# A change to a kernel

A Trainium2 kernel in raw Bass. Each change is traced through the code before it is run; then its result is given, and at the end why.

## The inputs

From the reference program:

~~~python
D_MODEL = 1024
BATCH = 1
SEQ = 256
DEPTH = 2
N_A = DEPTH // 2
N_B = DEPTH - N_A
HEAD_DIM = 64
CHUNK = 128
N_SG = 12
SG_WIDTH = N_SG * HEAD_DIM
DIL_PAIRS = ((128, 1), (512, 4), (2048, 16))
HEADS_PER_DIL = 4
N_DIL_HEADS = HEADS_PER_DIL * len(DIL_PAIRS)
DIL_Q_WIDTH = N_DIL_HEADS * HEAD_DIM
DIL_OUT_WIDTH = HEADS_PER_DIL * HEAD_DIM
N_MEM = 256
MEM_HEADS = 4
MEM_WIDTH = MEM_HEADS * HEAD_DIM
N_EXPERTS = 16
N_EXPERT_GROUPS = 4
EXPERTS_PER_GROUP = N_EXPERTS // N_EXPERT_GROUPS
TOP_K = 2
D_EXPERT = 1024
MOE_BLOCK = 128
ALPHA = (2 * DEPTH) ** 0.25
BETA = (8 * DEPTH) ** -0.25
LN_EPS = 1e-5
ATT_SCALE = 1.0 / math.sqrt(HEAD_DIM)
RET_HEADS = 8
RET_DK = 64
RET_DV = 128
RET_CHUNK = 128
RET_THETA = 10000.0
DSA_HEADS = 8
DSA_DIM = 64
ROT_DIM = DSA_DIM // 4
ROPE_THETA = 500000.0
IDX_HEADS = 4
IDX_DIM = 64
TOPK_MAX = 256
Q_BLOCK = 128
RWKV_HEADS = 8
RWKV_DIM = 64
DECAY_LORA = 64
AAA_LORA = 64
GATE_LORA = 128
RWKV_GN_EPS = 64e-5
D_FF = 2816
RMS_EPS = 1e-6
def setup_inputs(seed=0):
    out = dict(first_inputs(seed))
    for name, value in second_inputs(seed + 1).items():
        if name != "x":
            out[name + "_2"] = value
    return out
def setup_inputs(seed=0):
    import zlib
    import numpy as np
    out = dict(_drawn_inputs(seed))
    spreads = {}
    factors = {'sg_ln_g': 7.659,
     'sg_ln_b': 3.231,
     'norm_ffa_2': 2.7,
     'rwkv_w2_2': 8.0,
     'rwkv_a0_2': 2.848,
     'rwkv_k_k_2': 26.378,
     'rwkv_k_a_2': 5.21,
     'rwkv_ln_w_2': 16.819,
     'rwkv_ln_b_2': 23.986,
     'norm_ffb_2': 4.198,
     'norm_final_2': 22.842}
    for name, (base, spread) in spreads.items():
        noise = np.random.default_rng([zlib.crc32(name.encode()), seed]).standard_normal(out[name].shape)
        drawn = base * np.exp(spread * noise) if base else spread * noise
        out[name] = __import__('jax').numpy.asarray(drawn.astype(out[name].dtype))
    for name, factor in factors.items():
        out[name] = (out[name] * factor).astype(out[name].dtype)
    return out
~~~

## The kernel

This version passes the check below. Parts that the changes do not touch are left out, as marked.

~~~python
from contextlib import ExitStack
import math
import numpy as np
import concourse.bass as bass
from concourse import mybir
F32 = mybir.dt.float32
F32R = mybir.dt.float32r
I32 = mybir.dt.int32
ALU = mybir.AluOpType
ACT = mybir.ActivationFunctionType
AX = mybir.AxisListType
P = 128
D = 1024
KC = D // P
SEQ = 256
T = SEQ // P
# ... lines 17 to 37 left out
SCALE = 1.0 / math.sqrt(HD)
# ... lines 39 to 45 left out
BANKS = 4
BLK = 256
# ... lines 48 to 136 left out
    def next(self, k=1):
        self.n += k
        return self.value(self.n)
# ... lines 140 to 144 left out
    def take(self):
        place, turn = self.n % self.size, self.n // self.size
        self.n += 1
        return place, turn
# ... lines 149 to 151 left out
def build(nc, a, out, regions=("A", "moe0", "B", "moe1", "two"), layers_two=LAYERS):
    (c1_at, _), (c2_at, _) = constants()
    NC = max(max(v[1] for v in c1_at.values()), max(v[1] for v in c2_at.values()))
    with ExitStack() as ctx:
        def sb(name, shape, dt=F32):
            return ctx.enter_context(nc.sbuf_tensor(name, shape, dt))
        def sem(name):
            return ctx.enter_context(nc.semaphore(name))
# ... lines 160 to 165 left out
        X = sb("x_tok", [P, T, D])
        XT, XH = sb_twice("x_chan", [P, KC, SEQ])
        H, H_parts = sb_twice("h_tok", [P, T, D])
# ... lines 169 to 172 left out
        ps = ctx.enter_context(nc.psum_tensor("psum", [P, 8, 512], F32))
# ... lines 174 to 197 left out
        ident = tab(c1_at, "ident")
        def stage_semaphores(tag, slots):
            return ([sem(f"piece_full{b}{tag}") for b in range(BANKS)],
                    [sem(f"piece_free{b}{tag}") for b in range(BANKS)],
                    [sem(f"slot_loaded{s}{tag}") for s in range(slots)],
                    sem("acc_full" + tag), sem("acc_free" + tag), sem("slots_used" + tag),
                    sem("vector_to_tensor" + tag), sem("scalar_to_tensor" + tag),
                    sem("vector_to_scalar" + tag), sem("scalar_to_vector" + tag))
        RING_OF = {"A": SLOTS, "moe0": EXPERT_SLOTS, "B": SLOTS, "moe1": EXPERT_SLOTS, "two": RAW}
        SEMS = {r: stage_semaphores("_" + r, slots) for r, slots in RING_OF.items()}
        s_full, s_free, s_slot, s_acc_full, s_acc_free, s_used, s_v2p, s_a2p, s_v2a, s_a2v = SEMS["A"]
        def use(semaphores):
            nonlocal s_full, s_free, s_slot, s_acc_full, s_acc_free, s_used, s_v2p, s_a2p, s_v2a, s_a2v
            s_full, s_free, s_slot, s_acc_full, s_acc_free, s_used, s_v2p, s_a2p, s_v2a, s_a2v = semaphores
        s_aj = sem("sum_job_used")
        s_result = sem("result_in_x")
        s_nb = sem("passes_known")
# ... lines 215 to 220 stand in the diff
        s_load = {n: sem(f"loaded_{n}") for n in
                  ("norms", "x", "mem", "tables1", "tables2", "ident", "sgw", "router", "brouter", "gb", "rows", "lora", "w0")}
        s_out = sem("stored")
        block = ctx.enter_context(nc.Block())
        class Engine:
            def __init__(self, eng, name):
                self.e, self.name = eng, name
                self.jobs, self.pieces = Ring(SLOTS), Ring(BANKS)
                self.c = {k: Counter(s) for k, s in
# ... lines 230 to 236 stand in the diff
                use(SEMS[name])
                self.jobs, self.pieces = Ring(RING_OF[name]), Ring(BANKS)
                self.next_high, self.in_high = 0, {}
                for k in ("acc", "accf", "v2p", "a2p", "v2a", "a2v"):
# ... lines 241 to 294 left out
            def skip(self, k=1):
                self.pieces.n += k
            def take(self):
                return self.pieces.take()[0]
            def filled(self):
                return self.pieces.value((self.pieces.n - 1) // BANKS + 1)
            def emptied(self):
                return self.pieces.value((self.pieces.n - 1) // BANKS + 1)
            def read_out(self, n):
                return self.pieces.value(n // BANKS + 2)
        class Tensor(Engine):
            def pad(self):
                while self.pieces.n % BANKS:
                    b = self.take()
                    self.e.wait_ge(s_free[b], self.emptied())
# ... lines 310 to 312 left out
            def mm(self, *args, **kw):
                return nc.tensor.matmul(*args, **kw)
            def transposes(self, blocks):
                b = self.take()
                self.e.wait_ge(s_free[b], self.emptied())
# ... lines 318 to 325 left out
            def gemm_tok(self, act, kc=KC, n=BLK, col=0, width=None, slot=None, first_inc=None):
# ... lines 327 to 330 left out
                self.e.wait_ge(s_free[b], self.emptied())
# ... lines 332 to 341 left out
            def gemm_chan(self, act, ready=None):
# ... lines 343 to 345 left out
                self.e.wait_ge(s_free[b], self.emptied())
# ... lines 347 to 354 left out
        class Stream(Engine):
# ... lines 356 to 369 left out
            def load(self, src, n, width):
                s, r = self.jobs.take()
                self.wait_slot(() if self.before is None else (EXPERT_SLOTS - SLOTS + s,))
                self.e.dma_start(ring[:, s, :n * width].rearrange("p (k n) -> p k n", n=width),
                                 src.rearrange("(k p) n -> p k n", p=P)).then_inc(s_slot[s], 16)
# ... lines 375 to 388 left out
        class Relay(Engine):
            def freed(self, jobs=1, pieces=1):
                for _ in range(pieces):
                    b, r = self.pieces.take()
                self.e.wait_ge(s_full[b], self.pieces.value(r + 1))
                self.jobs.n += jobs
                self.e.sem_inc(s_used, jobs)
# ... lines 396 to 407 left out
            def sync(self):
                self.e.drain()
# ... lines 410 to 421 left out
        def tiny(*shape):
            size = int(np.prod(shape))
            lo = tiny_at[0]
            tiny_at[0] += size
            assert tiny_at[0] <= 1152
            r = small[:, lo:lo + size]
            if len(shape) == 2:
                r = r.rearrange("p (a b) -> p a b", b=shape[1])
            elif len(shape) == 3:
                r = r.rearrange("p (a b c) -> p a b c", b=shape[1], c=shape[2])
            return r
        lay = Layout()
# ... lines 434 to 441 left out
        lay = Layout(special)
        QT, KT, VV = lay(6, SEQ), lay(6, SEQ), lay(T, SG)
        SBUFF, BIAS = lay(2, T, SEQ), lay(2, T, SEQ)
        lay = Layout(after_mem)
# ... lines 446 to 451 left out
        LSUM, MX, NMX, RCP = (tiny(DIL_HEADS, T) for _ in range(4))
        ST, MVAR, RSTD = tiny(T, 12, 6)[:, :, 0:4, :], tiny(T, 2), tiny(T)
        EPS, LNEPS, READY = tiny(1), tiny(1), tiny(1)
# ... lines 455 to 483 left out
        def copy_channels(en, mine, dst, n_chunks, gain=None, bias=None):
            for i, c in enumerate(range(0, n_chunks, 2)):
# ... lines 486 to 491 left out
                for j in range(m):
                    src, o = ps[:, b, j * SEQ:(j + 1) * SEQ], dst[:, c + j, :]
                    if gain is not None:
                        if mine:
                            last = nc.vector.tensor_scalar(o, src, gain[:, c + j:c + j + 1], bias[:, c + j:c + j + 1],
                                                           ALU.mult, ALU.add)
                        else:
                            last = nc.scalar.activation(o, src, ACT.Identity, scale=gain[:, c + j:c + j + 1],
                                                        bias=bias[:, c + j:c + j + 1])
                    elif mine:
                        last = nc.vector.tensor_copy(o, src)
# ... lines 503 to 513 stand in the diff
                    for j in range(2):
                        c = 2 * i + j
                        last = nc.tensor.transpose(ps[:, b, j * SEQ + t * P:j * SEQ + (t + 1) * P],
                                                   src[:, t, c * P:(c + 1) * P], ident)
                    if t == T - 1:
                        last.then_inc(s_full[b], 1)
            return entry
        def chunk_ready(entry, k):
            if k % 2 == 0:
                pe.e.wait_ge(s_free[(entry + k // 2) % BANKS], pe.read_out(entry + k // 2))
        def pe_scores(heads, q, k, first_inc=None):
            for h in heads:
                b = pe.take()
                pe.e.wait_ge(s_free[b], pe.emptied())
# ... lines 528 to 533 left out
        def v_scores(heads, probs, bias=None):
            for h in heads:
                b = v.take()
                v.e.wait_ge(s_full[b], v.filled())
                if bias is None:
                    nc.vector.tensor_reduce(MX[:, h, :], heads2(b), AX.X, ALU.max)
                    v.sync()
                    nc.vector.tensor_scalar(NMX[:, h, :], MX[:, h, :], -SCALE, None, ALU.mult).then_inc(s_v2a, 1)
                    continue
                more = bias(h)
                if h != heads[0] and h != heads[1]:
                    v.e.wait_ge(s_a2v, v.c["a2v"].next())
# ... lines 546 to 550 left out
                nc.vector.tensor_scalar(NMX[:, h, :], MX[:, h, :], -1.0, None, ALU.mult).then_inc(s_v2a, 1)
            if bias is not None:
                v.e.wait_ge(s_a2v, v.c["a2v"].next(2))
            else:
                for n in range(v.pieces.n - len(heads), v.pieces.n):
                    v.e.wait_ge(s_free[(n) % BANKS], v.read_out(n))
        def s_scores(heads, probs, bias=False):
            for h in heads:
                if bias:
                    s.skip()
                    s.e.wait_ge(s_v2a, s.c["v2a"].next())
                    i = heads.index(h) % 2
                    for t in range(T):
                        last = nc.scalar.activation(probs[:, h, t, :], BUF["scores"][:, i, t, :], ACT.Exp,
                                                    bias=NMX[:, h, t:t + 1], accum_out=LSUM[:, h, t:t + 1])
                    last.then_inc(s_a2v, 1)
                else:
                    b = s.take()
                    s.e.wait_ge(s_full[b], s.filled())
                    s.e.wait_ge(s_v2a, s.c["v2a"].next())
                    for t in range(T):
                        last = nc.scalar.activation(probs[:, h, t, :], ps[:, b, t * SEQ:(t + 1) * SEQ], ACT.Exp,
                                                    bias=NMX[:, h, t:t + 1], scale=SCALE,
                                                    accum_out=LSUM[:, h, t:t + 1])
# ... lines 575 to 582 left out
        def pe_values(heads, probs, val, out_head, first, final, bank0=4):
# ... lines 584 to 589 left out
            def values(h, i, n):
                pe.e.wait_ge(s_free[(n) % BANKS], pe.read_out(n))
# ... lines 592 to 599 left out
            for i, h in enumerate(heads):
                pe.e.wait_ge(s_v2p, pe.c["v2p"].next())
# ... lines 602 to 614 left out
        def v_norm(buf, n, eps, gain=None, bias=None):
# ... lines 616 to 624 left out
            nc.vector.tensor_scalar(RSTD[:, :], MVAR[:, :, 1], eps, None, ALU.add).then_inc(s_v2a, 1)
# ... lines 626 to 628 left out
            v.e.wait_ge(s_a2v, v.c["a2v"].next())
# ... lines 630 to 633 left out
        def s_root(x=None):
            s.e.wait_ge(s_v2a, s.c["v2a"].next())
            x = RSTD[:, :] if x is None else x
            nc.scalar.activation(x, x, ACT.Sqrt).then_inc(s_a2v, 1)
        def v_root_of(t):
            nc.vector.bn_aggr(MVAR[:, t, :], ST[:, t, :, :]).then_inc(s_v2a, 1)
        def s_stds():
            for t in range(T):
                s.e.wait_ge(s_v2a, s.c["v2a"].next())
                nc.scalar.activation(RSTD[:, t:t + 1], MVAR[:, t, 1:2], ACT.Sqrt, bias=LNEPS[:, :]).then_inc(s_a2v, 1)
        def s_root_table():
            nc.scalar.activation(READY[:, :], EPS[:, :], ACT.Sqrt)
        def v_rstd(t):
            v.e.wait_ge(s_a2v, v.c["a2v"].next())
# ... lines 648 to 662 left out
        def s_load_gb(gain, bias, n):
            s.e.wait_ge(s_v2a, s.c["v2a"].next())
            for j, x in enumerate((gain, bias) if bias is not None else (gain,)):
                s.e.dma_start(GB[:, j, 0:n], x.partition_broadcast(P)).then_inc(s_load["gb"], 16)
        def v_gb_free():
            v.sync()
            nc.vector.nop().then_inc(s_v2a, 1)
# ... lines 670 to 697 left out
        def v_add_experts(l):
            for t in range(T):
# ... lines 700 to 707 left out
                nc.vector.bn_aggr(MVAR[:, t, :], ST[:, t, 0:2, :]).then_inc(s_v2a, 1)
# ... lines 709 to 714 left out
        def pe_a():
            pe.e.wait_ge(s_load["ident"], 16)
# ... lines 717 to 720 left out
            pe.e.wait_ge(s_free[(2) % BANKS], pe.read_out(2))
            pe.e.wait_ge(s_free[(3) % BANKS], pe.read_out(3))
            pe.gemm_chan(MEMT)
            pe.gemm_tok(MEMT)
            pe.e.wait_ge(s_free[(6) % BANKS], pe.read_out(6))
            pe.e.wait_ge(s_free[(7) % BANKS], pe.read_out(7))
# ... lines 727 to 735 left out
            pe.e.wait_ge(s_free[(q_piece) % BANKS], pe.read_out(q_piece))
            pe_scores(MH, mem_q, mem_k(0))
            pe.gemm_chan(MEMT)
            pe.e.wait_ge(s_v2p, pe.c["v2p"].next())
            for i in range(3):
                b = pe.take()
                pe.e.wait_ge(s_free[b], pe.emptied())
# ... lines 743 to 748 left out
            pe.e.wait_ge(s_v2p, pe.c["v2p"].next())
# ... lines 750 to 853 left out
        def pe_b():
            pe.stage("B")
            entry = pe_turn_tokens(X)
# ... lines 857 to 859 left out
            for n in range(4):
                pe.e.wait_ge(s_free[(pe.pieces.n - 1 - n) % BANKS], pe.read_out(pe.pieces.n - 1 - n))
# ... lines 862 to 872 left out
        def s_b():
# ... lines 874 to 883 left out
            s.e.wait_ge(s_v2a, s.c["v2a"].next())
            nc.scalar.activation(LSE[:, :, :], LSUM[:, :, :], ACT.Ln).then_inc(s_a2v, 1)
            s.e.wait_ge(s_v2a, s.c["v2a"].next())
            nc.scalar.activation(LW[:, :, :], LSE[:, :, :], ACT.Exp).then_inc(s_a2v, 1)
# ... lines 888 to 892 left out
        def v_b():
# ... lines 894 to 901 left out
            def bias(h):
# ... lines 903 to 910 left out
            nc.vector.nop().then_inc(s_v2a, 1)
            v.e.wait_ge(s_a2v, v.c["a2v"].next())
# ... lines 913 to 921 left out
            last.then_inc(s_v2a, 1)
            v.e.wait_ge(s_a2v, v.c["a2v"].next())
# ... lines 924 to 971 left out
        def pe_moe(l):
            pe.stage(f"moe{l}")
            entry = pe_turn_tokens(X)
# ... lines 975 to 977 left out
            pe.e.wait_ge(s_free[b], pe.emptied())
# ... lines 979 to 990 left out
            pe.e.wait_ge(s_v2p, pe.c["v2p"].next())
            b = pe.take()
            pe.e.wait_ge(s_free[b], pe.emptied())
# ... lines 994 to 1001 left out
            def two_pieces():
                opened = [pe.take() for _ in range(2)]
                for b in opened:
                    pe.e.wait_ge(s_free[b], pe.emptied())
                return opened
            def step(j, opened, act, first=None):
# ... lines 1008 to 1016 left out
                for kk in range(2):
                    for half in range(2):
# ... lines 1019 to 1023 left out
                        if j == 3 and kk == 1:
                            last.then_inc(s_full[opened[half]], 1)
                if j < 3:
                    last.then_inc(s_half, 1)
            def gather(i):
                b = pe.take()
                pe.e.wait_ge(s_free[b], pe.emptied())
# ... lines 1031 to 1036 left out
            def read(piece):
                pe.e.wait_ge(s_free[piece % BANKS], pe.read_out(piece))
# ... lines 1039 to 1051 left out
            def down(last):
                up_piece = pe.pieces.n - 2
                pe.e.wait_ge(s_v2p, pe.c["v2p"].next())
                gathered = [] if last else [gather(0)]
                turned = []
                for i in range(2):
                    read(up_piece + i)
                    pe.transposes([(jj * P, pair_rows(HG, i * 4 + jj), P, P) for jj in range(4)])
                    turned.append(pe.pieces.n - 1)
                if not last:
                    gathered.append(gather(1))
# ... lines 1063 to 1073 left out
                def scatter(t, half):
                    return pe.mm(ps[:, 4 + 2 * t + half, :], PGT[:, t * P:(t + 1) * P],
                                 YD[:, half * 512:(half + 1) * 512], start=False, stop=last, skip_group_check=True)
                if last:
                    for half in range(2):
                        read(down_piece + half)
# ... lines 1080 to 1082 left out
                else:
                    for half in range(2):
                        read(down_piece + half)
                        for t in range(T):
                            scatter(t, half)
                return gate
            pe.e.wait_ge(s_v2p, pe.c["v2p"].next())
            rest(begin([gather(0), gather(1)]), 0)
# ... lines 1091 to 1104 stand in the diff
                s.e.wait_ge(s_full[b], s.filled())
                nc.scalar.activation(dst, ps[:, b, 0:dst.shape[1]], ACT.Copy).then_inc(s_free[b], 1)
            def pair(last):
                s.other_jobs(24)
                for half in range(2):
                    b = s.take()
                    s.e.wait_ge(s_full[b], s.filled())
                    nc.scalar.activation(SILU[:, half, :], ps[:, b, :], ACT.Silu).then_inc(s_free[b], 1)
# ... lines 1113 to 1125 left out
        def v_moe(l):
# ... lines 1127 to 1141 left out
            nc.vector.tensor_tensor(LG[:, :, :], logits, over_experts(MX[:, 0, :]), ALU.subtract).then_inc(s_v2a, 1)
            v.sync()
            nc.vector.nop().then_inc(s_free[b], 1)
            nc.vector.nop().then_inc(s_v2a, 1)
            v.e.wait_ge(s_a2v, v.c["a2v"].next())
# ... lines 1147 to 1206 left out
            nc.vector.tensor_reduce(CNT[:, 0:1], ps[:, b, 32:48], AX.X, ALU.max).then_inc(s_free[b], 1)
# ... lines 1208 to 1232 left out
            def pair(i, last):
# ... lines 1234 to 1241 left out
                for half in range(2):
# ... lines 1243 to 1245 left out
                    v.e.wait_ge(s_free[gate % BANKS], v.read_out(gate))
# ... lines 1247 to 1265 left out
        def g_moe(l):
            g.stage(f"moe{l}")
            g.skip(6 + 2)
            def steps_done(n):
                for _ in range(n):
                    g.e.wait_ge(s_half, g.c["half"].next())
# ... lines 1272 to 1288 left out
        def sp_moe(l):
            sp.stage(f"moe{l}")
            used, old = sp.before
            def rows_of_expert(w, e, j, pr):
                src = a[w][l, bass.ds(pr * 2 + e, 1), j * 2 * P:(j + 1) * 2 * P, :]
                sp.e.lower_val(src.offset * 4)
                return src.rearrange("o (p k) n -> p (o k) n", p=P)
            def one(w, e, j, pr):
                sl, r = sp.jobs.take()
                src = rows_of_expert(w, e, j, pr)
# ... lines 1299 to 1302 left out
                sp.e.dma_start(EXPERT_ROWS[sl], src).then_inc(s_slot[sl], 16)
# ... lines 1304 to 1314 left out
            for i, (w, e) in enumerate((w, e) for w in ("w_gate", "w_up") for e in range(2)):
                src = rows_of_expert(w, e, 3, 0)
                if i == 3:
                    sp.e.wait_ge(s_routed, l + 1)
                sp.e.dma_start(FIRST_ROWS[i], src).then_inc(s_first[i], 16)
# ... lines 1320 to 1327 left out
        PV = tiny(PV_N)
        PV_BOTH = tiny(LAYERS * PV_STEP)
        OMMU, OMKA = tiny(RW_CHUNKS), tiny(4)
        SS = tiny(T)
        ROWS = sb("parameter_rows", [P, P])
        LORA, G2 = GB[:, 1, 0:512], GB[:, 1, 512:1024]
        W0R = sb("decay_bias_row", [1, 512])
        PC = tiny(4, 4)
        RSS = tiny(T, RH)
# ... lines 1337 to 1343 stand in the diff
        GATEB, MTMP = lay(2, T, BLK), lay(T, BLK)
        branch = lay.at
        RQKT, RTMP = lay(T, D), lay(4, T, 4, 32)
        RVT, RGT, QKT, STM, RO = lay(T, D), lay(T, D), lay(KC, SEQ), lay(4, 384), lay(T, D)
        YTL = view(8704, KC, SEQ, of=W_parts)
        XLM = lay(KC, SEQ, of=W_parts)
        DT, DTMP, DTV = lay(T, D), lay(4, T, 16, 8), lay(T, HD)
        lay = Layout(branch)
        DCT = lay(KC, SEQ)
        IS, RL, WORKD, MASK = lay(T, SEQ), lay(T, SEQ), lay(T, SEQ), lay(T, SEQ)
        DPRB, DSB, DPTR = lay(DH, T, SEQ), lay(2, T, SEQ), lay(2, T, SEQ)
        TOP8 = tiny(T, 8)
        lay = Layout()
# ... lines 1357 to 1359 left out
        lay = Layout(8192)
# ... lines 1361 to 1371 left out
        GATES_W = view(4096, T, D)
# ... lines 1373 to 1375 left out
        XTM = view(lo, 2 * WH, CH)
        def pv(name, n=None):
            lo = PV_AT[name]
# ... lines 1379 to 1397 stand in the diff
            sl = s.job()
            buf, before = s.high(in_h)
            s.e.wait_ge(s_slot[sl], s.landed())
# ... lines 1401 to 1403 left out
        def v_part_low(in_h=False):
            sl = v.job()
            buf, _ = v.high(in_h)
            v.e.wait_ge(s_hi, v.c["hi"].next())
            nc.vector.tensor_tensor(ring_parts[:, sl, :], ring[:, sl, :], f32(HIGH[buf]), ALU.subtract).then_inc(s_split, 1)
        def pe_parts(n, in_h=False):
            pe.e.wait_ge(s_split, pe.c["split"].next())
            sl = pe.job()
            buf, _ = pe.high(in_h)
# ... lines 1413 to 1426 left out
        def pe_tok(act, entry=None):
            w = pe_parts(BLK)
            b = pe.take()
            pe.e.wait_ge(s_free[b], pe.emptied())
# ... lines 1431 to 1437 left out
        def pe_chan(act):
            w = pe_parts(BLK)
            b = pe.take()
            pe.e.wait_ge(s_free[b], pe.emptied())
# ... lines 1442 to 1446 left out
        def s_high(dst, gain):
            for c in range(0, KC, 2):
                b = s.take()
                s.e.wait_ge(s_full[b], s.filled())
                for j in range(2):
                    last = nc.scalar.activation(dst[:, c + j, :], ps[:, b, j * SEQ:(j + 1) * SEQ], ACT.Copy,
                                                scale=1.0 if gain is None else gain[:, c + j:c + j + 1])
                last.then_inc(s_a2v, 1)
        def v_low(dst, high, gain):
            for c in range(0, KC, 2):
                b = v.take()
                v.e.wait_ge(s_a2v, v.c["a2v"].next())
# ... lines 1459 to 1464 left out
                    last = nc.vector.tensor_tensor(flat(dst[:, c:c + 2, :]), ps[:, b, :], flat(f32(high[:, c:c + 2, :])),
                                                   ALU.subtract)
                last.then_inc(s_free[b], 1)
# ... lines 1468 to 1476 stand in the diff
            def down(i):
                w = part(D)
                pe.e.wait_ge(s_v2p, pe.c["v2p"].next())
                final = i == FF_STEPS - 1
                for t, j in [(t, j) for t in range(T) for j in range(2)] if final else \
# ... lines 1482 to 1484 left out
                    for half in range(2):
                        last = products(ps[:, 4 + 2 * t + half, :], h,
                                        [x[:, j, half * 512:(half + 1) * 512] for x in w],
# ... lines 1488 to 1492 left out
            for i in range(FF_STEPS):
                w = [part(BLK), part(BLK)]
                for j in range(2):
                    b = pe.take()
                    pe.e.wait_ge(s_free[b], pe.emptied())
                    for half in range(2):
                        for k in range(KC):
                            if i == 0 and j == 0 and half == 0:
                                chunk_ready(entry, k)
                            last = products(ps[:, b, half * SEQ:(half + 1) * SEQ],
# ... lines 1503 to 1508 stand in the diff
        def s_ffn_early():
            for n in range(ff_jobs(0)):
                s_part_high(n % 4 == 3)
        def v_ffn_early():
            for n in range(ff_jobs(0)):
# ... lines 1514 to 1543 stand in the diff
                v.sync()
                hi, lo = AH[:, 2 * i:2 * i + 2, :], AL[:, 2 * i:2 * i + 2, :]
                nc.vector.tensor_copy(hi, FTMP[:, :, :])
                v.sync()
                nc.vector.tensor_tensor(lo, FTMP[:, :, :], f32(hi), ALU.subtract).then_inc(s_v2p, 1)
            if ahead is not None:
                ahead()
# ... lines 1551 to 1564 stand in the diff
                    g.e.sem_inc(s_used, 1)
            g.e.wait_ge(s_acc_full, g.c["acc"].next(T))
            g.jobs.n += 1
            g.e.sem_inc(s_used, 1)
# ... lines 1569 to 1571 left out
        def sp_ffn(w_in, w_out, l):
            wi, wo = of_layer(w_in, l), of_layer(w_out, l)
            for i in range(FF_STEPS):
                sp.load(wi[:, i * BLK:(i + 1) * BLK], KC, BLK)
                sp.load(wi[:, D_FF + i * BLK:D_FF + (i + 1) * BLK], KC, BLK)
                if i:
                    sp.load(wo[(i - 1) * BLK:i * BLK, :], 2, D)
            sp.load(wo[(FF_STEPS - 1) * BLK:, :], 2, D)
# ... lines 1580 to 1584 left out
        def s_load_rows():
            at = 0
            for name, n in PV_ROWS.items():
                for l in range(LAYERS):
                    lo = l * PV_STEP + at
                    s.e.dma_start(ROWS[lo:lo + n, :], a[name + "_2"][l:l + 1, :].rearrange("o (c p) -> (o c) p", p=P))\
                        .then_inc(s_load["rows"], 16)
                at += n
# ... lines 1593 to 1596 left out
        def v_params():
            b = v.take()
            v.e.wait_ge(s_full[b], v.filled())
            nc.vector.tensor_copy(PV_BOTH[:, :], ps[:, b, 0:LAYERS * PV_STEP]).then_inc(s_free[b], 1)
            v.sync()
            v.pad(owner=True)
        def v_params_of(l):
            nc.vector.tensor_copy(PV[:, :], PV_BOTH[:, bass.ds(l * PV_STEP, PV_N)])
            v.sync()
            nc.vector.tensor_scalar(OMMU[:, :], pv("rwkv_mu"), -1.0, 1.0, ALU.mult, ALU.add)
            nc.vector.tensor_scalar(OMKA[:, :], pv("rwkv_k_a"), -1.0, 1.0, ALU.mult, ALU.add)
            v.sync()
# ... lines 1609 to 1614 left out
        def s_merge_retention():
            for n in range(4):
                s_ahead(18 + 2 * n, 19 + 2 * n)
                if n >= 2:
                    s.e.wait_ge(s_free[(s.pieces.n - 3) % BANKS], s.read_out(s.pieces.n - 3))
# ... lines 1620 to 1623 left out
        def v_merge_retention(n):
# ... lines 1625 to 1627 left out
            v.e.wait_ge(s_free[(v.pieces.n - 2) % BANKS], v.read_out(v.pieces.n - 2))
            nc.vector.tensor_tensor(H[:, :, gate_cols(n)], GATEB[:, n % 2], heads2(b), ALU.mult).then_inc(s_free[b], 1)
# ... lines 1630 to 1643 left out
        def v_add_gated(n, b, gates, tmp):
            m = H[:, :, gate_cols(n)]
            nc.vector.tensor_tensor(tmp, gates, heads2(b), ALU.mult).then_inc(s_free[b], 1)
            v.sync()
            return nc.vector.tensor_tensor(m, m, tmp, ALU.add)
        def v_merge_sparse(n):
# ... lines 1650 to 1652 left out
            v.e.wait_ge(s_free[(v.pieces.n - 2) % BANKS], v.read_out(v.pieces.n - 2))
# ... lines 1654 to 1664 left out
        def s_merge_rwkv():
            s.e.wait_ge(s_gates, s.c["gates"].next(4))
            for n in range(4):
                last = nc.scalar.activation(GATES_W[:, :, gate_cols(n)], heads2(4 + n), ACT.Sigmoid)
            last.then_inc(s_a2v, 1)
            s.skip(4)
            s_ahead(41)
        def v_merge_rwkv():
            v.e.wait_ge(s_a2v, v.c["a2v"].next())
# ... lines 1674 to 1681 left out
        def g_merge_rwkv():
            for _ in range(4):
                g.e.wait_ge(s_gates, g.c["gates"].next())
# ... lines 1685 to 1705 left out
        def pe_retention(entry):
            for n in range(12):
                pe_tok((XH, XLM), None if n else entry)
            pe.e.wait_ge(s_v2p, pe.c["v2p"].next())
            pe.to_channels(RQKT, KC)
            for n in range(4):
                pe.e.wait_ge(s_free[(pe.pieces.n - 1 - n) % BANKS], pe.read_out(pe.pieces.n - 1 - n))
            def scores(h):
                b = pe.take()
                pe.e.wait_ge(s_free[b], pe.emptied())
# ... lines 1716 to 1720 left out
            for h0 in range(0, RH, 2):
                b = pe.take()
                pe.e.wait_ge(s_free[b], pe.emptied())
                for h in (h0, h0 + 1):
                    pe.e.wait_ge(s_free[(num[h]) % BANKS], pe.read_out(num[h]))
# ... lines 1726 to 1737 left out
            pe.e.wait_ge(s_v2p, pe.c["v2p"].next())
            pe.to_channels(RO, KC)
        def s_retention():
# ... lines 1741 to 1745 left out
            for n in range(4):
# ... lines 1747 to 1749 left out
                nc.scalar.activation(RGT[:, :, n * BLK:(n + 1) * BLK], heads2(b), ACT.Silu).then_inc(s_free[b], 1)
# ... lines 1751 to 1872 left out
        def v_sparse():
# ... lines 1874 to 1890 left out
            src = IS
            for i in range(TOPK // 8):
# ... lines 1893 to 1898 left out
                src = WORKD
# ... lines 1900 to 1923 left out
        def pe_headsum(src, n_chunks=4):
# ... lines 1925 to 2142 left out
        def s_rwkv():
# ... lines 2144 to 2155 left out
            for c in range(0, 4, 2):
                b = s.take()
                s.e.wait_ge(s_full[b], s.filled())
                for j in range(2):
                    last = nc.scalar.activation(WA[:, c + j, :], ps[:, b, j * SEQ:(j + 1) * SEQ], ACT.Sigmoid,
                                                bias=pv("rwkv_a0")[:, c + j:c + j + 1])
# ... lines 2162 to 2221 left out
        def v_rwkv():
# ... lines 2223 to 2239 left out
            nc.vector.nop().then_inc(s_v2a, 1)
# ... lines 2241 to 2251 left out
            for n in (rates, rates + 1):
                v.e.wait_ge(s_free[n % BANKS], v.read_out(n))
# ... lines 2254 to 2387 left out
            for c in range(0, 4, 2):
                b = v.take()
                v.e.wait_ge(s_full[b], v.filled())
                for j in range(2):
                    y = YO[:, c + j]
                    last = nc.vector.scalar_tensor_tensor(y, y, pv("rwkv_ln_w")[:, c + j:c + j + 1],
# ... lines 2394 to 2400 left out
        def g_rwkv():
            for _ in range(7):
                g.freed()
# ... lines 2404 to 2410 left out
            g.skip(6 + WH + 2 + 6 * (n_levels - 2) + 4 + 4 + 6 * N_CH - 4 + 5)
        def pe_two():
            pe.stage("two")
# ... lines 2414 to 2419 stand in the diff
                pe_sparse()
                pe_rwkv()
                pe_merge_rwkv()
                entry = pe.pieces.n
                for c in range(0, KC, 2):
                    pe.e.wait_ge(s_v2p, pe.c["v2p"].next())
                    pe.transposes([(j * SEQ + t * P, H[:, t, (c + j) * P:(c + j + 1) * P], P, P)
                                   for j in range(2) for t in range(T)])
                for n in range(4):
                    pe_tok((XH, XLM), None if n else entry)
                pe_ffn()
        def s_two():
            s.stage("two")
            s_root_table()
            s_stds()
# ... lines 2435 to 2441 stand in the diff
                if l == 0:
                    s.e.dma_start(C[:, P:a["tables2"].shape[1]], a["tables2"][:, P:]).then_inc(s_load["tables2"], 16)
                    s.e.dma_start(GB[:, 0, :], a["norm_final_2"].partition_broadcast(P)).then_inc(s_load["gb"], 16)
                s_params(l)
                s_rms()
                s_high(XH, pv("norm_mix"))
# ... lines 2448 to 2450 left out
                s_merge_rwkv()
                s_high(XH, None)
                s_ahead(42)
# ... lines 2454 to 2464 stand in the diff
                v_rstd(t)
                nc.vector.scalar_tensor_tensor(X[:, t, :], X[:, t, :], MVAR[:, t, 0:1], GB[:, 0, :],
# ... lines 2467 to 2479 stand in the diff
                v_rms()
                v_low(XLM, XH, pv("norm_mix"))
                v.e.wait_ge(s_load["tables2"], 16)
# ... lines 2483 to 2489 left out
                v_ffn_early()
                v_residual(2, 1.0, 1)
                b = v.take()
# ... lines 2493 to 2506 stand in the diff
                                               ALU.mult, ALU.mult).then_inc(s_result, 1)
        def g_two():
            g.stage("two")
            g.skip()
            g.pad()
            for l in range(layers_two):
# ... lines 2513 to 2519 left out
                for _ in range(4):
                    g.freed()
                g_ffn()
        def sp_two():
            sp.stage("two")
            for l in range(layers_two):
# ... lines 2526 to 2532 left out
                sp.blocks(of_layer("w_out_2", l), 0, D)
# ... lines 2534 to 2549 left out
        def _(e):
            program(pe, "pe")
        @block.vector
        def _(e):
# ... lines 2554 to 2563 left out
        def _(e):
            program(s, "s")
        @block.gpsimd
        def _(e):
# ... lines 2568 to 2572 left out
        def _(e):
            program(sp, "sp")
            for t in range(T):
                e.wait_ge(s_result, t + 1)
                e.dma_start(out[t * P:(t + 1) * P, :], X[:, t, :]).then_inc(s_out, 16)
# ... lines 2578 to 2590 left out
    (_, tables1), (_, tables2) = constants()
# ... lines 2592 to 2609 left out
~~~

## The check

Each version is built for the chip and then run in the instruction-level simulator with its race detector on. The run must end, and the outputs must be finite and agree with the reference within bounds. A version can fail by a data race, a semaphore race, a deadlock, NaN or inf, wrong values, a read of memory that it has not written, or a refusal by the build. The simulator fills memory that was never written with NaN and refuses most reads of bytes that still belong to an earlier tile.

## Change 1, to the kernel above

~~~diff
--- before.py
+++ after.py
@@ -215,6 +215,7 @@
         s_hi, s_split = sem("high_parts"), sem("weights_split")
         s_gates = sem("gates_full")
         s_half = sem("expert_rows_used")
+        s_x, s_root_known = sem("tokens_ready"), sem("token_roots")
         s_room = sem("arena_free_for_experts")
         s_routed = sem("channels_read_by_router")
         s_first = [sem(f"first_rows_loaded{i}") for i in range(4)]
@@ -230,7 +231,7 @@
                           (("acc", s_acc_full), ("accf", s_acc_free), ("v2p", s_v2p), ("a2p", s_a2p),
                            ("v2a", s_v2a), ("a2v", s_a2v), ("nb", s_nb), ("aj", s_aj),
                            ("hi", s_hi), ("split", s_split),
-                           ("gates", s_gates), ("half", s_half))}
+                           ("gates", s_gates), ("half", s_half), ("x", s_x), ("root", s_root_known))}
                 for k, s in s_load.items():
                     self.c["l_" + k] = Counter(s, 16)
             def stage(self, name):
@@ -503,11 +504,11 @@
                     else:
                         last = nc.scalar.activation(o, src, ACT.Copy)
                 last.then_inc(s_free[b], 1)
-        def pe_turn_tokens(src=H):
+        def pe_turn_tokens(src=H, ready=None):
             entry = pe.pieces.n
             banks = [pe.take() for _ in range(KC // 2)]
             for t in range(T):
-                pe.e.wait_ge(s_v2p, pe.c["v2p"].next())
+                pe.e.wait_ge(ready or s_v2p, pe.c["x" if ready else "v2p"].next())
                 for i, b in enumerate(banks):
                     if t == 0:
                         pe.e.wait_ge(s_free[b], pe.pieces.value((entry + i) // BANKS + 1))
@@ -1091,14 +1092,14 @@
             loops(pe, l, later_pairs(pe), lambda i: rest(down(False)))
             down(True)
         def s_moe(l):
-            if l == 0:
-                s_load_rows()
             s.stage(f"moe{l}")
             s_stds()
             copy_channels(s, 0, XT, KC, norm_col("ln1_g", l), norm_col("ln1_b", l))
             s.e.wait_ge(s_v2a, s.c["v2a"].next())
             nc.scalar.activation(flat(PR), flat(LG), ACT.Exp).then_inc(s_a2v, 1)
             s_load_gb(a["ln2_g"][l], a["ln2_b"][l], D)
+            if l == 0:
+                s_load_rows()
             s.skip(2)
             def evict(dst):
                 b = s.take()
@@ -1337,7 +1338,8 @@
         WI = tiny(T, IH)
         lay = Layout()
         AH, AL, XL = (lay(n, SEQ, of=W_parts) for n in (D_FF // P, D_FF // P, KC))
-        FSIL, FTMP = lay(2, SEQ), lay(2, SEQ)
+        FSIL, FTMP, RATE = lay(2, SEQ), lay(2, SEQ), lay(SEQ)
+        HALF_RATE = tiny(T)
         HIGH = [ring_parts[:, RAW + i, :] for i in range(HIGHS)] + [H_parts.rearrange("p t n -> p (t n)")]
         lay = Layout()
         YTH = lay(KC, SEQ, of=W_parts)
@@ -1379,19 +1381,21 @@
             return PV[:, lo:lo + PV_ROWS[name]]
         def v_rms(between=None):
             for t in range(T):
-                v.e.wait_ge(s_a2v, v.c["a2v"].next())
+                v.e.wait_ge(s_root_known, v.c["root"].next())
                 nc.vector.reciprocal(RSTD[:, t:t + 1], RSTD[:, t:t + 1])
                 v.sync()
                 nc.vector.tensor_scalar(H[:, t, :], X[:, t, :], RSTD[:, t:t + 1], None, ALU.mult).then_inc(s_v2p, 1)
                 if t == 0 and between is not None:
                     between()
+        def s_rate(t):
+            s.e.wait_ge(s_x, s.c["x"].next())
+            nc.scalar.activation(H[:, t, :], X[:, t, :], ACT.Square, accum_out=SS[:, t:t + 1])
+            s.sync()
+            nc.scalar.activation(RSTD[:, t:t + 1], SS[:, t:t + 1], ACT.Sqrt, bias=EPS[:, :],
+                                 scale=1.0 / D).then_inc(s_root_known, 1)
         def s_rms():
             for t in range(T):
-                s.e.wait_ge(s_v2a, s.c["v2a"].next())
-                nc.scalar.activation(H[:, t, :], X[:, t, :], ACT.Square, accum_out=SS[:, t:t + 1])
-                s.sync()
-                nc.scalar.activation(RSTD[:, t:t + 1], SS[:, t:t + 1], ACT.Sqrt, bias=EPS[:, :],
-                                     scale=1.0 / D).then_inc(s_a2v, 1)
+                s_rate(t)
         def f32(x):
             return x.bitcast(F32)
         def s_part_high(in_h=False):
@@ -1468,9 +1472,17 @@
         FF_STEPS = D_FF // BLK
         ff_jobs = lambda i: (2 if i == 0 else 3) if i < FF_STEPS else 1
         def pe_ffn():
-            entry = pe_turn_tokens()
+            entry = pe_turn_tokens(X, s_x)
             pe.e.wait_ge(s_acc_free, pe.c["accf"].next())
             done = [0]
+            def spread_rates():
+                pe.e.wait_ge(s_v2p, pe.c["v2p"].next())
+                b = pe.take()
+                pe.e.wait_ge(s_free[b], pe.emptied())
+                for t in range(T):
+                    last = pe.mm(ps[:, b, t * P:(t + 1) * P], RSTD[:, t:t + 1].broadcast_to([P, P]), ident,
+                                 start=True, stop=True)
+                last.then_inc(s_full[b], 1)
             def part(n):
                 done[0] += 1
                 return pe_parts(n, done[0] % 4 == 0)
@@ -1503,6 +1515,8 @@
                                             [x[:, k, j * P:(j + 1) * P] for x in w[half]],
                                             [x[:, k, :] for x in (XH, XL)], k == 0, k == KC - 1)
                     last.then_inc(s_full[b], 1)
+                    if i == 0 and j == 0:
+                        spread_rates()
                 if i:
                     down(i - 1)
             down(FF_STEPS - 1)
@@ -1514,30 +1528,50 @@
                 v_part_low(n % 4 == 3)
         def s_ffn(gain, ahead=None):
             n = ff_jobs(0)
+            s_rate(0)
             s_high(XH, gain)
+            s_rate(1)
             for i in range(FF_STEPS):
                 for _ in range(ff_jobs(i + 1)):
                     s_part_high(n % 4 == 3)
                     n += 1
                 for j in range(2):
-                    if i:
-                        s.e.wait_ge(s_free[(s.pieces.n - 2) % BANKS], s.read_out(s.pieces.n - 2))
-                    b = s.take()
-                    s.e.wait_ge(s_full[b], s.filled())
-                    nc.scalar.activation(FSIL[:, j, :], ps[:, b, 0:SEQ], ACT.Silu).then_inc(s_a2v, 1)
+                    s.skip()
+                    if i == 0 and j == 0:
+                        s.skip()
+                    s.e.wait_ge(s_v2a, s.c["v2a"].next())
+                    nc.scalar.activation(FSIL[:, j, :], FTMP[:, j, :], ACT.Silu).then_inc(s_a2v, 1)
             if ahead is not None:
                 ahead()
             s_root_table()
+        def v_rates():
+            v.e.wait_ge(s_root_known, v.c["root"].next(T))
+            nc.vector.reciprocal(RSTD[:, :], RSTD[:, :]).then_inc(s_v2p, 1)
+            v.sync()
+            nc.vector.tensor_scalar(HALF_RATE[:, :], RSTD[:, :], 0.5, None, ALU.mult)
         def v_ffn(gain, ahead=None):
             n = ff_jobs(0)
             v_low(XL, XH, gain)
+            v_rates()
             for i in range(FF_STEPS):
                 for _ in range(ff_jobs(i + 1)):
                     v_part_low(n % 4 == 3)
                     n += 1
                 v.sync()
+                banks = []
                 for j in range(2):
                     b = v.take()
+                    banks.append((b, v.filled()))
+                    if i == 0 and j == 0:
+                        r = v.take()
+                        v.e.wait_ge(s_full[r], v.filled())
+                        nc.vector.tensor_copy(RATE[:, :], ps[:, r, 0:SEQ]).then_inc(s_free[r], 1)
+                        v.sync()
+                for j, (b, full) in enumerate(banks):
+                    v.e.wait_ge(s_full[b], full)
+                    nc.vector.tensor_tensor(FTMP[:, j, :], ps[:, b, 0:SEQ], RATE[:, :], ALU.mult).then_inc(s_v2a, 1)
+                v.sync()
+                for j, (b, _) in enumerate(banks):
                     v.e.wait_ge(s_a2v, v.c["a2v"].next())
                     nc.vector.tensor_tensor(FTMP[:, j, :], FSIL[:, j, :], ps[:, b, SEQ:2 * SEQ],
                                             ALU.mult).then_inc(s_free[b], 1)
@@ -1551,14 +1585,14 @@
             for t in range(T):
                 v.e.wait_ge(s_acc_full, v.c["acc"].next())
                 nc.vector.scalar_tensor_tensor(
-                    X[:, t, :], ps[:, 4 + 2 * t:6 + 2 * t, :].rearrange("p a b -> p (a b)"), 0.5, X[:, t, :],
-                    ALU.mult, ALU.add).then_inc(s_v2a, 1)
+                    X[:, t, :], ps[:, 4 + 2 * t:6 + 2 * t, :].rearrange("p a b -> p (a b)"), HALF_RATE[:, t:t + 1],
+                    X[:, t, :], ALU.mult, ALU.add).then_inc(s_x, 1)
             v.sync()
             nc.vector.nop().then_inc(s_acc_free, 1)
         def g_ffn():
             g.skip(4)
             for i in range(FF_STEPS):
-                g.freed(2, 2)
+                g.freed(2, 2 if i else 3)
                 if i:
                     g.e.wait_ge(s_aj, g.c["aj"].next())
                     g.jobs.n += 1
@@ -2414,6 +2448,7 @@
             pe_params()
             for l in range(layers_two):
                 pe_ffn()
+                pe.c["x"].next(T)
                 entry = pe_turn_tokens()
                 pe.e.wait_ge(s_load["tables2"], 16)
                 pe_retention(entry)
@@ -2435,7 +2470,6 @@
             s.skip()
             s.pad()
             for l in range(layers_two):
-                s_rms()
                 if l == 0:
                     s_ffn_early()
                 s_ffn(pv("norm_ffa"), lambda: s_ahead(0, 1))
@@ -2454,11 +2488,15 @@
                 s_ffn_early()
                 s.skip(4)
                 s_root_table()
-                s_rms()
                 s_ffn(pv("norm_ffb"), s_ffn_early if l + 1 < layers_two else None)
             s_rms()
         def v_two():
             v.stage("two")
+            v_params()
+            v_params_of(0)
+            def early_and_params(l):
+                v_params_of(l)
+                v_ffn_early()
             v_add_experts(1)
             v.e.wait_ge(s_load["gb"], 160)
             for t in range(T):
@@ -2467,13 +2505,8 @@
                                                ALU.subtract, ALU.mult)
                 v.sync()
                 nc.vector.scalar_tensor_tensor(X[:, t, :], X[:, t, :], RSTD[:, t:t + 1], GB[:, 1, :],
-                                               ALU.mult, ALU.add).then_inc(s_v2a, 1)
-            def params(l):
-                if l == 0:
-                    v_params()
-                v_params_of(l)
+                                               ALU.mult, ALU.add).then_inc(s_x, 1)
             for l in range(layers_two):
-                v_rms(lambda: params(l))
                 if l == 0:
                     v_ffn_early()
                 v_ffn(pv("norm_ffa"), lambda: v_ahead(0, 1))
@@ -2493,14 +2526,13 @@
                 v.e.wait_ge(s_full[b], v.filled())
                 for t in range(T):
                     last = X[:, t, 3 * BLK:4 * BLK]
-                    nc.vector.tensor_tensor(last, last, ps[:, b, t * BLK:(t + 1) * BLK], ALU.add).then_inc(s_v2a, 1)
+                    nc.vector.tensor_tensor(last, last, ps[:, b, t * BLK:(t + 1) * BLK], ALU.add).then_inc(s_x, 1)
                 v.sync()
                 nc.vector.nop().then_inc(s_free[b], 1)
-                v_rms()
-                v_ffn(pv("norm_ffb"), v_ffn_early if l + 1 < layers_two else None)
+                v_ffn(pv("norm_ffb"), (lambda: early_and_params(l + 1)) if l + 1 < layers_two else None)
             v.e.wait_ge(s_load["gb"], 176)
             for t in range(T):
-                v.e.wait_ge(s_a2v, v.c["a2v"].next())
+                v.e.wait_ge(s_root_known, v.c["root"].next())
                 nc.vector.reciprocal(RSTD[:, t:t + 1], RSTD[:, t:t + 1])
                 v.sync()
                 nc.vector.scalar_tensor_tensor(X[:, t, :], X[:, t, :], RSTD[:, t:t + 1], GB[:, 0, :],
~~~

### Trace

**Step 1, the hunks in order.**
- Semaphores `s_x` and `s_root_known` are added, with counters "x" and "root".
- `pe_turn_tokens` can wait on `s_x` instead of `s_v2p`.
- `s_load_rows` moves behind `s_load_gb` in `s_moe(0)`.
- `RATE` (256 words, arena) and `HALF_RATE` (2 words, `small`) are new.
- `v_rms` waits on root. `s_rate` is split out of `s_rms` and waits on x.
- `pe_ffn` transposes X and adds piece `spread_rates`.
- `s_ffn` runs `s_rate(0)`, `s_high`, `s_rate(1)`, and its Silu now reads `FTMP`.
- `v_rates` is new, and `v_ffn` scales gates by `RATE` and the result by `HALF_RATE`.
- `g_ffn` frees 3 pieces at i=0.
- `pe_two` skips two x counts. `s_two` and `v_two` drop the rms calls before the FFNs. `v_params` moves ahead of `v_add_experts`. Layer 1's parameters are copied inside the `ahead` call.

**Step 2, arithmetic.** The row rate is pulled out of the normalisation. Gate and up come out channel by token, and the gain is per channel, still in `s_high`/`v_low`. The spread matmul gives out[m,n] = sum_k RSTD[k]·ident[k,n] = RSTD[n], the token's rate in every partition. Gate is multiplied by it before Silu. Up stays unscaled, and `HALF_RATE` = 0.5·rate multiplies row t after the down product, which is linear. The algebra agrees.

**Step 3, s_x counts.** The vector adds 2 at entry, then per layer 2 (ffn a), 2 (residual), 2 (ffn b).
- Tensor: ffn a waits 1, 2; `pe.c["x"].next(T)` moves to 4; ffn b waits 5, 6; layer 1 ffn a waits 7, 8.
- Scalar: ffn a 1, 2; mid `s_rms` 3, 4; ffn b 5, 6; then 7, 8; the trailing `s_rms` takes the last two.

Neither is off by a turn. There is one incrementing engine and the value never falls. `stage` resets only acc, accf, v2p, a2p, v2a, a2v, and x is not among them.

**Step 4, root, v2p, v2a, a2v.**
- Root: 2 increments per norm, met by `next(T)` in `v_rates`, by two waits in `v_rms`, and by two in the final loop.
- v2p per FFN: one from `v_rates`, then one per step. The tensor engine takes one in `spread_rates` and one per `down`, in that order.
- v2a per FFN: 22 from the `FTMP` products against 22 scalar waits. X updates left v2a and rms waits left it too.
- a2v: 4 from `s_high` and 22 Silus, matched by 4 in `v_low` and 22.

**Step 5, pieces.** Tensor: 4 + (j0, rates, j1) + 10·2 = 27. Vector: 4 in `v_low`, then b, r, b at i=0, then 20. Scalar: 4 taken, 22 skips plus one. Gpsimd: skip(4), 3, then 20. All reach 27. The relay's wait at i=0 falls on the last of three, j1's full, so both weight jobs have been read.

**Step 6, can the extra piece deadlock?** Take entry in bank 0. j0 uses bank 0, rates bank 1, j1 bank 2, all freed by `v_low`. The rates piece needs v2p from `v_rates`, which precedes every in-loop `v_part_low`; it needs `s_rate(1)`, which waits only on x and follows `s_high`, whose inputs are already transposed. Step 1 takes bank 3 and then bank 0, and the latter needs the vector's step 0. That needs low parts of jobs 2, 3, 4. Job 4 at worst needs job 0's buffer, released after j1, which has no wait on it. Step 2 takes bank 1 (freed by the `RATE` copy) and bank 2 (step 0 j1). From there each piece waits on step i-2; last step i=10 takes pieces 25 and 26 against 21 and 22 of step 8. No cycle in the printed lines. The body of `high` is left out.

**Step 7, FTMP and FSIL.** The vector writes `FTMP[:, j]` with an increment, the scalar reads it and increments a2v, and the vector overwrites `FTMP[:, j]` only after `v.e.wait_ge(s_a2v, ...)`. The removed scalar wait on `s_free` guarded FSIL reuse. Now the scalar's step i+1 waits for a product issued after `v.sync()`, a drain behind the vector's read of FSIL in step i. Same-engine read after write of `RATE` has `v.sync()`; the Trainium skill's vector page warns a DRAIN between ops alone does not fence, but this is an explicit drain instruction, and HALF_RATE has later ones too.

**Step 8, RSTD.** `s_rate` writes it after x, so the entry norm's vector read of row t is finished. The in-place reciprocal waits for both roots, and its own increment releases the tensor read. The next writer is mid `s_rms`, behind x from the acc_full update; matmuls finish in program order, so the spread read is over.

**Step 9, H is scratch and also a HIGH buffer.** `s_rate` writes H. Early jobs 0 and 1 are not in H; job 3 is, later on the same engine after a drain. Job 31 is the last in H and belongs to step 10's up product, before `down(10)`; job 32 is not in H. So the x of row 0 suffices even while row 1's down runs. The merged H of ffn b was transposed before the residual's x.

**Step 10, `s_ffn_early` without the preceding `s_rms`.** It writes HIGH in `ring_parts` at layer 0. Could experts of moe1 still be reading there? `s_stds` before it takes two v2a from `bn_aggr` in `v_add_experts(1)`, behind the expert sums. That closes it.

**Step 11, parameters.** At entry PV is written before the vector's first x, and scalar's `s_high` follows `s_rate(0)`. Layer 1's copy lands in `ahead`; the scalar's last norm_ffb read signalled a2v, which `v_low` awaited. The new values are drained before x of ffn b, so layer 1's gain is current. `v_params` needs only `pe_params`, first in `pe_two`, ahead of any x wait. ROWS has its own tensor, and its later DMAs still precede `s_two`; the body of `pe_params`, with its wait, is left out.

**Step 12, space and legality.** RATE spans words 14336 to 14592; another layout from the same start reaches at least 18432, so it fits. It overlaps RO, written only in retention; the vector alone touches RATE. The tiny total cannot be formed. The spread matmul has fp32 operands in SBUF, a stride-0 stationary and output of 256 words in one bank. Its two halves each start and do not accumulate, so clearing the bits harms nothing. The vector product has one PSUM input.

**Step 13, weighing.** No fault was met. The riskiest new access is the scalar's Silu read of `FTMP` with the vector's overwrite, closed by the a2v wait; next is the extra piece's bank rotation, closed by `v_rates` preceding the loop. Remaining doubt lies in left-out bodies and the tiny total. The forecast is that the version will pass.

Verdict before the run: it passes the check (chance of passing: 83 in 100).

### Result

The version passed the check. It also gave the right result on a Trainium2 chip.

## Why change 1 passed

A near version failed with a data race:

~~~text
PsumBankConflict: PSUM bank conflict (core 0): DVE READ(psum) and the earlier PE WRITE(psum) both use PSUM bank 0, partitions 0-31, and nothing orders them: the earlier instruction is PE instruction #2779 and engine DVE is only synchronized with PE instructions through #2777.
Prior Instruction I-1861 :  PE Matmult out=[dt.float32@psum_set+256:[[4096, 128], [1, 128]]] in=[dt.float32@tables_set:[[4320, 128], [1, 128]], dt.float32@x_tok_set+128:[[2048, 128], [1, 128]]] start_tensor_calc=True stop_tensor_calc=True is_transpose=True tile_size=(128, 128) tile_position=(0, 0) 
[cut]
~~~

From that version to this one:

~~~diff
--- before.py
+++ after.py
@@ -216,5 +216,5 @@
         s_gates = sem("gates_full")
         s_half = sem("expert_rows_used")
-        s_x = sem("tokens_ready")
+        s_x, s_root_known = sem("tokens_ready"), sem("token_roots")
         s_room = sem("arena_free_for_experts")
         s_routed = sem("channels_read_by_router")
@@ -232,5 +232,5 @@
                            ("v2a", s_v2a), ("a2v", s_a2v), ("nb", s_nb), ("aj", s_aj),
                            ("hi", s_hi), ("split", s_split),
-                           ("gates", s_gates), ("half", s_half), ("x", s_x))}
+                           ("gates", s_gates), ("half", s_half), ("x", s_x), ("root", s_root_known))}
                 for k, s in s_load.items():
                     self.c["l_" + k] = Counter(s, 16)
@@ -1382,5 +1382,5 @@
         def v_rms(between=None):
             for t in range(T):
-                v.e.wait_ge(s_a2v, v.c["a2v"].next())
+                v.e.wait_ge(s_root_known, v.c["root"].next())
                 nc.vector.reciprocal(RSTD[:, t:t + 1], RSTD[:, t:t + 1])
                 v.sync()
@@ -1393,5 +1393,5 @@
             s.sync()
             nc.scalar.activation(RSTD[:, t:t + 1], SS[:, t:t + 1], ACT.Sqrt, bias=EPS[:, :],
-                                 scale=1.0 / D).then_inc(s_a2v, 1)
+                                 scale=1.0 / D).then_inc(s_root_known, 1)
         def s_rms():
             for t in range(T):
@@ -1546,5 +1546,5 @@
             s_root_table()
         def v_rates():
-            v.e.wait_ge(s_a2v, v.c["a2v"].next(T))
+            v.e.wait_ge(s_root_known, v.c["root"].next(T))
             nc.vector.reciprocal(RSTD[:, :], RSTD[:, :]).then_inc(s_v2p, 1)
             v.sync()
@@ -2533,5 +2533,5 @@
             v.e.wait_ge(s_load["gb"], 176)
             for t in range(T):
-                v.e.wait_ge(s_a2v, v.c["a2v"].next())
+                v.e.wait_ge(s_root_known, v.c["root"].next())
                 nc.vector.reciprocal(RSTD[:, t:t + 1], RSTD[:, t:t + 1])
                 v.sync()
~~~

The fragile place is `v_low`. Its only printed wait before reading a transposed bank is `v.e.wait_ge(s_a2v, v.c["a2v"].next())`, so each a2v increment must mean that `s_high` has read that piece. `s_high` itself first waits on `s_full[b]`.

The scalar order is now `s_rate(0)`, `s_high`, `s_rate(1)`. In the near version `s_rate` ended in `.then_inc(s_a2v, 1)`, so an FFN opened with one rate increment followed by four piece increments. The vector's first wait, meant for `s_high`'s first piece, was met by the rate of row 0. `v_low` then ran one piece early.

The message fits: DVE reads PSUM bank 0 against a transpose from `x_tok_set+128` to `psum_set+256`, which is row 0, chunk 1, j = 1. DVE was synchronized with PE only through #2777, while the write is #2779. The exact DVE line is cut, so `v_low`'s first read is the likely one.

The passing version ends `s_rate` in `.then_inc(s_root_known, 1)`, and `v_rates` waits with `v.c["root"].next(T)`. In the printed lines of an FFN's norm and steps, only `s_high`'s pieces and the Silus then count on a2v. The rule that a count names a position in the increment order comes from the code. That same-bank accesses need ordering comes from the message and the Trainium skill's PSUM page.

The trace in hindsight. The forecast was right. Step 4 decided it: "4 from `s_high` and 22 Silus, matched by 4 in `v_low` and 22", with rates on root. It balanced totals without asking what a rate increment between them would release.

Step 9 is false in "Job 31 is the last in H and belongs to step 10's up product". Step i ≥ 1 loads jobs 3i-1, 3i and 3i+1, so step 10 loads 29, 30 and 31, and job 31 holds the output weights used by `down(9)`. It still precedes `down(10)`, so the close stands.

Step 13 named the `FTMP` overwrite as riskiest; the near run points to a2v order instead. Steps 6, 11 and 12 rested partly on left-out bodies and the tiny total; the pass settles those for the simulated run.

To carry over. When a producer's new signal is moved in front of a series already counted on the same semaphore, match each increment to its wait in issue order as well as in total. Check which PSUM bank read the first, wrongly met wait would release.
